# A change to a kernel

A Trainium2 kernel in raw Bass. Each change is traced through the code before it is run; then its result is given, and at the end why.

## The inputs

From the reference program:

~~~python
D_MODEL = 1024
BATCH = 1
SEQ = 1024
DEPTH = 2
DEC_BATCH = 8
DEC_SEQ = 1
PAST_LEN = 2048
PAGE_SIZE = 128
N_MIXERS = 2
HEAD_DIM = 64
RWKV_HEADS = D_MODEL // HEAD_DIM
DECAY_LORA = 64
AAA_LORA = 64
GATE_LORA = 128
N_MIX_VEC = 6
ATT_HEADS = D_MODEL // HEAD_DIM
KV_HEADS = 4
GROUP = ATT_HEADS // KV_HEADS
WINDOW = 128
ATT_BLOCK = 128
ROPE_DIM = HEAD_DIM // 4
ROPE_THETA = 500000.0
D_FF = 4 * D_MODEL
N_RWKV = (DEPTH + N_MIXERS - 1) // N_MIXERS
N_ATTN = DEPTH // N_MIXERS
NORM_EPS = 1e-6
LNX_EPS = 64e-5
N_ADA = 6
kernel_name = 'rwkv7_swa_sink_hybrid_decode_step'
~~~

The reference program's inputs, by name, type and shape:

~~~text
x_prompt: float32 [1, 1024, 1024]
x_sample: float32 [8, 1, 1024]
c_prompt: float32 [1, 1024]
c_sample: float32 [8, 1024]
state_wkv: float32 [1, 8, 16, 64, 64]
state_shift: float32 [1, 8, 1024]
cache_k: float32 [1, 8, 128, 4, 64]
cache_v: float32 [1, 8, 128, 4, 64]
norm1_g: float32 [2, 1024]
norm2_g: float32 [2, 1024]
ada_w: float32 [2, 1024, 6144]
ada_b: float32 [2, 6144]
mlp_up: float32 [2, 1024, 4096]
mlp_down: float32 [2, 4096, 1024]
final_g: float32 [1024]
rw_mix: float32 [1, 6, 1024]
rw_wr: float32 [1, 1024, 1024]
rw_wk: float32 [1, 1024, 1024]
rw_wv: float32 [1, 1024, 1024]
rw_wo: float32 [1, 1024, 1024]
rw_w0: float32 [1, 1024]
rw_w1: float32 [1, 1024, 64]
rw_w2: float32 [1, 64, 1024]
rw_a0: float32 [1, 1024]
rw_a1: float32 [1, 1024, 64]
rw_a2: float32 [1, 64, 1024]
rw_g1: float32 [1, 1024, 128]
rw_g2: float32 [1, 128, 1024]
rw_kk: float32 [1, 1024]
rw_ka: float32 [1, 1024]
rw_rk: float32 [1, 16, 64]
rw_lnx_g: float32 [1, 1024]
rw_lnx_b: float32 [1, 1024]
at_wqkv: float32 [1, 1024, 1536]
at_bqkv: float32 [1, 1536]
at_wo: float32 [1, 1024, 1024]
at_sink: float32 [1, 16]
~~~

## The kernel

This version passes the check below. Parts that the changes do not touch are left out, as marked.

~~~python
from contextlib import ExitStack, contextmanager
import numpy as np
import concourse.bass as bass
from concourse import mybir
F32 = mybir.dt.float32
F32R = mybir.dt.float32r
ALU = mybir.AluOpType
ACT = mybir.ActivationFunctionType
AX = mybir.AxisListType.X
D = 1024
DB = D // 128
SEQ = 1024
DEC = 8
NV = 1 + DEC
TOK = SEQ + DEC
NT = 3
TT = TOK // NT
HD = 64
HEADS = D // HD
C = 64
# ... lines 21 to 24 left out
FF_GROUPS = 4
KV = 4
WIN = 128
# ... lines 28 to 48 left out
def shape_constants():
# ... lines 50 to 59 left out
    partner = np.where(d < 8, p + 8, np.where(d < 16, p - 8, p))
# ... lines 61 to 70 left out
    rot = (d < 16)[:, None]
# ... lines 72 to 78 left out
    def __init__(self, eng, sem, per=0, i=0, base=0):
        self.eng, self.sem, self.n = eng, sem, 0
# ... lines 81 to 101 left out
def build(nc, io):
    with ExitStack() as root:
        net = Net()
        net.nc, net.io, net.done = nc, io, []
        def sb(name, shape, dt=F32):
            return root.enter_context(nc.sbuf_tensor(name, shape, dt))
# ... lines 108 to 125 left out
        with ExitStack() as high:
            panels = 2 * DB * 128
            high.enter_context(nc.sbuf_tensor("below", [128, nc.sbuf_bytes_remaining // 4 - 2 * panels - 6 * TT], F32))
# ... lines 129 to 134 left out
        with ExitStack() as rwkv:
# ... lines 136 to 138 left out
            with ExitStack() as mixed:
# ... lines 140 to 146 left out
                with ExitStack() as lora:
# ... lines 148 to 151 left out
                    with ExitStack() as first:
                        net.s_lateS = nc.alloc_semaphore(name="late_shift")
                        net.X = first.enter_context(nc.sbuf_tensor("X0", [128, DB, TOK], F32))
# ... lines 155 to 173 left out
        with ExitStack() as plain:
            one = [plain.enter_context(nc.sbuf_tensor(f"one{n}", [128, DB, TOK], F32R)) for n in "HL"]
            with ExitStack() as pair:
                two = [pair.enter_context(nc.sbuf_tensor(f"two{n}", [128, DB, TOK], F32R)) for n in "HL"]
# ... lines 178 to 190 left out
class Ada:
    GROUP = 2048
    def __init__(self, net, ctx, tag, slots=4, strips=1, strip=None, ring=None, acc=None, accT=None):
        nc = net.nc
        self.net, self.slots = net, slots
        sem = lambda name: net.semaphore(f"{tag}_{name}")
        self.ring = ctx.enter_context(nc.sbuf_tensor(f"{tag}_ring", [128, slots, self.GROUP], F32)) if ring is None else ring
        self.strips = [ctx.enter_context(nc.sbuf_tensor(f"{tag}_strip{i}", [128, 512], F32))[:] for i in range(strips)] if strip is None else [strip]
        self.acc = ctx.enter_context(nc.psum_tensor(f"{tag}_acc", [128, 512], F32)) if acc is None else acc
# ... lines 200 to 217 left out
    def turn(self, pe, g):
        pe.wait_ge(self.s_strip, g + 2)
        pe.wait_ge(self.s_mod, g + 1)
        strip = self.strips[g % len(self.strips)]
        for r in range(4):
            ins = pe.transpose(self.accT[:, r, :], strip[:, r * 128:(r + 1) * 128], c_(self.net, "ident"))
        ins.then_inc(self.s_accT, 1)
# ... lines 225 to 259 left out
def stage_tail(net, layer):
# ... lines 261 to 269 left out
    LAST = (FF_GROUPS - 1) * DB
# ... lines 271 to 292 left out
    with ExitStack() as ctx:
        def sb(name, shape, dt=F32):
            return ctx.enter_context(nc.sbuf_tensor(f"t{layer}_{name}", shape, dt))
        def sem(name):
            return net.semaphore(f"t{layer}_{name}")
# ... lines 298 to 305 left out
        acc = [bank(f"acc{i}") for i in range(4)]
# ... lines 307 to 316 left out
        if layer == 0:
            net.sems.append(net.s_lateY)
            s_in, s_saved = [sem(f"in{i}") for i in range(5)], [sem(f"saved{t}") for t in range(NT)]
            s_paff, s_padd, s_mod, s_kv = sem("paff"), sem("padd"), sem("mod"), sem("kv")
            ada = Ada(net, ctx, "ada3", slots=1, ring=shared[:, 0:Ada.GROUP].unsqueeze(1), strip=shared[:, 0:512], acc=spare[1], accT=spare[2][:].rearrange("p (r c) -> p r c", r=4))
        else:
# ... lines 323 to 326 left out
            TILES = [(i * 128, 128) for i in range(SEQ // 128)] + [(SEQ, DEC)]
# ... lines 328 to 344 left out
        def place(kind, p):
            flat = lambda x: x[:].rearrange("p b t -> p (b t)")
            if kind == "o" and p < HERE:
                return [x[:, p] for x in (wH, wL)]
            if kind == "o":
                return [flat(x)[:, p * 1024:(p + 1) * 1024].rearrange("p (k m) -> p k m", k=DB) for x in (GH, GL)]
            if (kind, p) in ring_of:
                return [x[:, ring_of[kind, p] % 2] for x in (wH, wL)]
            i = p - LAST - 2 if kind == "d" else DB - 2 + p
            return [flat(x)[:, i * 1024:(i + 1) * 1024].rearrange("p (k m) -> p k m", k=DB) for x in (HH, HL)]
# ... lines 355 to 368 left out
        def _(sp):
# ... lines 370 to 424 left out
            else:
                sp.wait_ge(s_nl, 3 * DB)
                sp.dma_start(fg, io["final_g"].rearrange("(a d) -> a d", a=1).to_broadcast([128, D])).then_inc(s_fg, 16)
                for i, (at, n) in enumerate(TILES):
                    sp.wait_ge(s_fy, 2 * i + 2)
                    to = io["out_y_prompt"][0, at:at + n] if n == 128 else io["out_y_sample"].rearrange("b o d -> (b o) d")
# ... lines 431 to 452 left out
        def _(pe):
# ... lines 454 to 491 left out
            def finish(i):
# ... lines 493 to 496 left out
                for h in range(2):
                    to = spare[2 * (i % 2) + h][:].rearrange("p (q c) -> p q c", q=4)
# ... lines 499 to 898 left out
PROLOGUE = 5
# ... lines 900 to 904 left out
def mlp_rounds():
    half = [[(j, (p,)) for j in range(PROLOGUE)] for p in range(2)]
# ... lines 907 to 910 left out
def stage_last(net):
# ... lines 912 to 918 left out
    R = len(rounds)
    jobs = [("o", m, q) for q in range(4) for m in range(DB)]
    weights, ends, mids, mid_bank = [], {}, [], {}
    def add_down(r, pair, ps, wide):
# ... lines 923 to 925 left out
        units = [(m, s) for s in spans for m in range(DB)] if wide else [(m, s) for m in range(DB) for s in spans]
# ... lines 927 to 971 left out
    turn, before, piece_at = {}, {}, {}
# ... lines 973 to 980 left out
    HALVES = 2 * PROLOGUE
# ... lines 982 to 988 left out
    STEPS = ["norm0", "norm1", "gain", "shift", "T1", "T3", "T2", "T4"] + [f"c{c}" for c in range(7)]
# ... lines 990 to 993 left out
    with ExitStack() as ctx:
        def sb(name, shape, dt=F32):
            return ctx.enter_context(nc.sbuf_tensor(f"t1_{name}", shape, dt))
        def sem(name):
            return net.semaphore(f"t1_{name}")
# ... lines 999 to 1004 left out
        acc = [bank(f"acc{i}") for i in range(4)]
        spare = [bank(f"spare{i}") for i in range(4)]
        TILES = [(i * 128, 128) for i in range(SEQ // 128)] + [(SEQ, DEC)]
# ... lines 1008 to 1013 left out
        def pieces(at, of=area):
            return of[at // 56][:, at % 56 * TQ:(at % 56 + 1) * TQ]
        def combined(p, c, i, low, of=area):
# ... lines 1017 to 1020 left out
        def combined4(p, c, low, of=area):
# ... lines 1022 to 1089 left out
        def _(sp):
# ... lines 1091 to 1137 left out
            for i, (at, n) in enumerate(TILES):
# ... lines 1139 to 1142 left out
                to = io["out_y_prompt"][0, at:at + n] if n == 128 else io["out_y_sample"].rearrange("b o d -> (b o) d")
# ... lines 1144 to 1147 left out
        def _(pool):
            def low(w):
                pool.wait_ge(s_high, w + 1)
                high, to = slot(w)
# ... lines 1152 to 1154 left out
            for m in range(2, DB):
                pool.wait_ge(s_ohigh, m - 1)
                high, to = wo_place(m)
# ... lines 1158 to 1191 left out
        def _(pe):
# ... lines 1193 to 1216 left out
            def product(u):
# ... lines 1218 to 1220 left out
                half = r < HALVES
                pe.wait_ge(s_low, w + 1)
                if name == "P1":
                    out = lead(r, p)
                    if r:
                        pe.wait_ge(s_p1, turn[before[r, p], p] + 1 if r > HALVES else turn[r, ps[0]])
                elif name == "P2":
                    out = second(r, p)
                    if r:
                        pe.wait_ge(s_r11, turn[before[r, p], p] + 1 if r > HALVES else turn[r, ps[0]])
# ... lines 1231 to 1251 left out
            def hidden(u):
# ... lines 1253 to 1258 left out
                if n < 4:
                    pe.wait_ge((s_c21, s_c12)[n % 2], turn[s, ps[0] if n < 2 else ps[-1]] + 1)
# ... lines 1261 to 1267 left out
            def finish(i):
                at, n = TILES[i]
                pe.wait_ge(s_add, added[mids[R][0] + (1 + sum(at + n > z for _, z in FINAL)) * DB - 1])
                if i == 0:
                    pe.wait_ge(s_r11, len(turn))
                if 2 <= i < len(TILES) - 1:
                    left(i - 2, pe.wait_ge)
                for h in range(2):
                    to = out_bank(i, h)[:].rearrange("p (q c) -> p q c", q=4)
# ... lines 1277 to 1297 left out
        def _(act):
# ... lines 1299 to 1365 left out
            def squared(r, p, quad):
                n, x = piece_at[r, p, quad], tile_of(r, p, quad)
                act.wait_ge({"11": s_r11, "22": s_c22, "21": s_c21, "12": s_c12}[quad], turn[r, p] + 1)
# ... lines 1369 to 1453 left out
        def _(dve):
# ... lines 1455 to 1553 left out
            def after(u):
                _, r, name, p = jobs[u]
                n, t, half = turn[r, p], tmp[p], r < HALVES
# ... lines 1557 to 1565 left out
                elif name == "P7":
                    if half:
                        dve.wait_ge(s_u2, n + 1)
                    dve.tensor_tensor(t[3], new, t[2] if half else first, ALU.add).then_inc(s_u3, 1)
                elif name == "P5":
                    dve.wait_ge(s_u3, n + 1)
                    dve.tensor_tensor(t[0] if half else t[3], new, t[3], ALU.add).then_inc(s_c22, 1)
                elif name == "P4":
                    dve.tensor_tensor(t[3] if half else t[0], new, t[3] if half else first, ALU.add).then_inc(s_c21, 1)
# ... lines 1575 to 1666 left out
        self.eng, self.sem, self.n = eng, sem, 0
# ... lines 1668 to 1675 left out
def stage_front(net):
    nc, io = net.nc, net.io
    X, hx = net.X, net.hx
    with ExitStack() as ctx:
        def sb(name, shape, dt=F32):
            return ctx.enter_context(nc.sbuf_tensor(f"f_{name}", shape, dt))
        def sem(name):
            return net.semaphore(f"f_{name}")
# ... lines 1684 to 1689 left out
        wide = ctx.enter_context(nc.psum_tensor("f_wide", [128, NT, 512], F32))
# ... lines 1691 to 1693 left out
        s_zero, s_sig, s_sil, s_csil = sem("zero"), sem("sig"), sem("sil"), sem("csil")
        s_tp, s_free, s_freeA = sem("tp"), sem("free"), sem("freeA")
        s_ss, s_ms, s_root, s_inv, s_diag, s_wide = sem("ss"), sem("ms"), sem("root"), sem("inv"), sem("diag"), sem("wide")
# ... lines 1697 to 1715 left out
        def _(sp):
# ... lines 1717 to 1719 left out
            sp.wait_ge(s_zero, 1)
# ... lines 1721 to 1751 left out
        def _(pe):
            def turn(what):
                n = turns.index(what)
                bank = tp[n % 2]
                if n >= 2:
                    pe.wait_ge(s_free, n - 1)
                    if n - 2 in turn_of.values():
                        pe.wait_ge(s_freeA, turns[n - 2] + 1)
                if what == "param":
                    pe.wait_ge(s_param, 16 * sum(len(t) for t in PARAM_TABLES))
                    for t in range(3):
                        ins = pe.transpose(bank[:, t, :], param_rows[:, t, :], ident)
                    ins.then_inc(s_tp, 1)
                    return
                if what == "c":
                    pe.wait_ge(s_sil, 1)
                    src, m = crow, NV
                elif what == "xs":
                    pe.wait_ge(s_xs, 16)
                    src, m = xsrow, DEC
                elif what == "shift":
                    pe.wait_ge(s_shift, 16)
                    src, m = rows[0:DEC], DEC
                else:
                    pe.wait_ge(s_x[what], 16)
                    src, m = xrow[:, what, :], 128
                for b in range(DB):
                    ins = pe.transpose(bank[:, b, 0:m], src[:, b * 128:(b + 1) * 128], ident[0:m, 0:m])
                ins.then_inc(s_tp, 1)
# ... lines 1781 to 1817 left out
        def _(act):
# ... lines 1819 to 1834 left out
            act.wait_ge(s_zero, 3)
            act.activation(junk[0:DEC], xsrow, ACT.Square, accum_out=ss[0:DEC, DB:DB + 1]).then_inc(s_ss, 1)
            for t in range(DB):
                act.wait_ge(s_x[t], 16)
                act.wait_ge(s_ss, t + 1)
                act.activation(junk[:], xrow[:, t, :], ACT.Square, accum_out=ss[:, t:t + 1]).then_inc(s_ss, 1)
# ... lines 1841 to 1869 left out
        def _(dve):
# ... lines 1871 to 1886 left out
            def mean(h):
                dve.wait_ge(s_ss, 5 + 4 * h)
# ... lines 1889 to 1908 left out
            dve.memset(param_rows[:], 0.0).then_inc(s_zero, 1)
            dve.memset(ss[:], 0.0).then_inc(s_zero, 1)
            dve.memset(csil[:], 0.0).then_inc(s_zero, 1)
# ... lines 1912 to 1915 left out
            dve.wait_ge(s_zero, 3)
# ... lines 1917 to 1971 left out
        sem = lambda name: net.semaphore(f"{tag}_{name}")
# ... lines 1973 to 1998 left out
def stage_loras(net):
    nc, io = net.nc, net.io
    with ExitStack() as ctx:
        def sb(name, shape, dt=F32):
            return ctx.enter_context(nc.sbuf_tensor(f"lora_{name}", shape, dt))
        def sem(name):
            return net.semaphore(f"lora_{name}")
# ... lines 2006 to 2010 left out
        acc = ctx.enter_context(nc.psum_tensor("lora_accg", [128, NT, 512], F32))
# ... lines 2012 to 2014 left out
        s_w2, s_acc, s_in, s_used = sem("w2"), sem("acc"), sem("inner"), sem("used")
# ... lines 2016 to 2070 left out
        def _(pe):
# ... lines 2072 to 2095 left out
            def second(b):
                pe.wait_ge(s_w2, 64)
                pe.wait_ge(s_in, 2 * NT)
# ... lines 2099 to 2130 left out
            pe.wait_ge(s_in, 3 * NT)
# ... lines 2132 to 2145 left out
        def _(act):
# ... lines 2147 to 2161 left out
            for n in range(NT):
                act.wait_ge(s_acc, n + 1)
                act.activation(inner[64:128, n * TT:(n + 1) * TT], ps[64:128, n, 0:TT], ACT.Copy).then_inc(s_in, 1)
            for n in range(NT):
                act.activation(inner[0:64, n * TT:(n + 1) * TT], ps[0:64, n, 0:TT], ACT.Tanh).then_inc(s_in, 1)
# ... lines 2167 to 2177 left out
            for n in range(NT):
                act.wait_ge(s_acc, NT + n + 1)
                act.activation(innerg[:, n * TT:(n + 1) * TT], acc[:, n, 0:TT], ACT.Sigmoid).then_inc(s_in, 1)
# ... lines 2181 to 2230 left out
def stage_kvr(net):
# ... lines 2232 to 2234 left out
    with ExitStack() as ctx:
        def sb(name, shape, dt=F32):
            return ctx.enter_context(nc.sbuf_tensor(f"kvr_{name}", shape, dt))
        def sem(name):
            return net.semaphore(f"kvr_{name}")
# ... lines 2240 to 2260 left out
        acc = ctx.enter_context(nc.psum_tensor("kvr_acc", [128, NT, 512], F32))
# ... lines 2262 to 2268 left out
        s_sq, s_ss, s_m, s_inv, s_exp = sem("sq"), sem("ss"), sem("max"), sem("inv"), sem("exp")
# ... lines 2270 to 2454 left out
        def _(pe):
            def squares(q):
# ... lines 2457 to 2461 left out
                ins.then_inc(s_ss, 1)
# ... lines 2463 to 2473 left out
            def turn(q):
                s = q % 2
                pe.wait_ge(s_free, (V0 + q) * NT + NT)
                if q == 0:
                    pe.wait_ge(s_Mev, DB)
                    pe.wait_ge(s_m, DB)
                else:
                    pe.wait_ge(s_tev, 3 * q)
                for h in range(2):
                    for i in range(4):
                        t = (4 * h + i) * 128
                        ins = pe.transpose(tb[h][:, i, :], v[:, s, t:t + 128], ident)
                    ins.then_inc(s_t, 1)
                pe.transpose(ps[0:DEC, 2, 0:128], v[:, s, SEQ:TOK], ident).then_inc(s_t, 1)
# ... lines 2488 to 2586 left out
        def _(act):
# ... lines 2588 to 2656 left out
            for p in range(NP):
# ... lines 2658 to 2696 left out
                if p == R0 + 3:
                    act.wait_ge(s_zst[1], 16)
                    for i in range(4):
                        to = ZX[:, 1, 1024 * i:1024 * i + 1024].rearrange("p (c t) -> p c t", t=C)
                        act.dma_start(to, net.sT[8 + 2 * i:10 + 2 * i].rearrange("c b p t -> p (c b) t")).then_inc(s_XT[1], 16)
# ... lines 2702 to 2716 left out
        def _(dve):
# ... lines 2718 to 2724 left out
            def chain_a(q):
# ... lines 2726 to 2740 left out
                dve.wait_ge(s_ss, q + 1)
# ... lines 2742 to 2843 left out
class Samples:
    ROWS = HD // NCH
    LINKS = 9
    def __init__(self, net, ctx):
# ... lines 2848 to 2851 left out
        sem = lambda name: net.semaphore(f"step_{name}")
        self.rows = sb("rows", [5 * DEC, D])
        self.vec = sb("vec", [128, 6, HD])
        self.S = sb("S", [128, HD, HD])
        self.t1, self.t2, self.t3 = (sb(n, [128, self.ROWS, HD]) for n in ("t1", "t2", "t3"))
        self.sa, self.y = sb("sa", [128, self.ROWS]), sb("y", [128, HD])
        self.s_S, self.s_t, self.s_tev = sem("S"), sem("t"), sem("tev")
        self.s_rows, self.s_vec, self.s_dv, self.s_out = sem("rows"), sem("vec"), sem("dv"), sem("out")
        self.s_var, self.s_root, self.s_inv, self.s_n, self.s_yT, self.s_kept = sem("var"), sem("root"), sem("inv"), sem("n"), sem("yT"), sem("kept")
    def turn(self, pe, banks):
        for n in range(2):
            for q in range(4):
                ins = pe.transpose(banks[n][0:5 * DEC, q, :], self.net.step_cols[:, 4 * n + q, :], c_(self.net, "ident"))
            ins.then_inc(self.s_t, 1)
# ... lines 2866 to 2876 left out
    def state(self, sp, i):
        rows = HD // 4
        sp.dma_start(self.S[:, bass.ds(i * rows, rows), :], self.net.io["state_wkv"][0][:, :, bass.ds(i * rows, rows), :].rearrange("s h i j -> (s h) i j")).then_inc(self.s_S, 16)
    def step(self, dve, c, part):
# ... lines 2881 to 2885 left out
        S, t1, t2, t3, sa, y = self.S[:, rows, :], self.t1[:], self.t2[:], self.t3[:], self.sa[:], self.y[:, rows]
# ... lines 2887 to 2903 left out
    def store(self, sp):
        sp.wait_ge(self.s_dv, NCH * self.LINKS + 1)
        sp.dma_start(self.net.io["out_wkv_sample"][0].rearrange("s h i j -> (s h) i j"), self.S[:]).then_inc(self.s_out, 16)
        sp.wait_ge(self.s_out, 16)
    def normal(self, dve):
        y, sq, one, two = self.y[:], self.t1[:].rearrange("p r d -> p (r d)")[:, 0:HD], self.sa[:, 0:1], self.sa[:, 1:2]
# ... lines 2910 to 2916 left out
        dve.tensor_scalar(two, two, 1.0 / HD, LNX_EPS, ALU.mult, ALU.add).then_inc(self.s_var, 1)
# ... lines 2918 to 2934 left out
def stage_scan(net):
    nc, io = net.nc, net.io
    Q = DB // 2
    BODY = 4
    with ExitStack() as ctx:
        def sb(name, shape, dt=F32):
            return ctx.enter_context(nc.sbuf_tensor(f"c_{name}", shape, dt))
        def sem(name):
            return net.semaphore(f"c_{name}")
# ... lines 2944 to 2949 left out
        S, U = sb("S", [128, DB, HD]), sb("U", [128, DB, HD])
# ... lines 2951 to 2967 left out
        s_zero, s_ld, s_ldV = sem("zero"), [sem("ld0"), sem("ld1")], [sem("ldV0"), sem("ldV1")]
        s_next = sem("next")
        s_U, s_SA, s_D, s_Y, s_G, s_Gev = sem("U"), sem("SA"), sem("D"), sem("Y"), sem("G"), sem("Gev")
        s_Uev, s_SAev, s_sum, s_S = sem("Uev"), sem("SAev"), sem("sum"), sem("S")
# ... lines 2972 to 3004 left out
        def _(sp):
            def load(i, s, first):
                two = i * 2 + s
                if not first:
                    sp.wait_ge(s_G, two * 4 - 4)
                for c in () if first and s == 0 else range(2):
                    for n, src in enumerate((net.sBt, net.sKt)):
                        for h in range(2):
                            sp.dma_start(BK[s][at(h), :, c, at(n ^ h)], src[:, at(h), bass.ds(two * 2 * C + c * C, C)].rearrange("b p t -> p b t")).then_inc(s_ld[s], 16)
                if not first:
                    sp.wait_ge(s_Y, two * 2 + 1)
# ... lines 3016 to 3018 left out
                sp.dma_start(Z[:, s].rearrange("p c b t -> p (c b) t"), net.sT[bass.ds(two * 2, 2)].rearrange("c b p t -> p (c b) t")).then_inc(s_ldV[s], 16)
                values(sp, two, s, (1,) if first and s == 0 else range(2))
# ... lines 3021 to 3066 left out
        def _(pe):
            both = [(b, h) for b in range(DB) for h in range(2)]
            def mm(out, lhsT, rhs, k, m, start, stop):
                return pe.matmul(out, lhsT, rhs, start=start, stop=stop, skip_group_check=True, tile_position=(64 * k, 64 * m))
            def grams(c, k, i, half):
                s, cc = k // 2, k % 2
                if half == 0 and cc == 0 and c:
                    pe.wait_ge(*loaded(s, i))
                pe.wait_ge(s_Gev, c * 4 + half * 2 + 2)
                for b, h in both[8 * half:8 * half + 8]:
                    ins = mm(pG[h][:, b - 4 * half, :], BK[s][at(h), b, cc, :], AR[s][at(h), b, :, cc, :], h, 0, True, True)
# ... lines 3078 to 3088 left out
            def chunk(c, k, i, last):
                s, cc, g = k // 2, k % 2, k % 2
                def outer(first):
                    for q in range(Q):
                        for b, h in ((2 * q, 0), (2 * q + 1, 1)) if first else ((2 * q, 1), (2 * q + 1, 0)):
                            ins = mm(pY[at(b % 2), b - b % 2 + h, :], AR[s][at(h), b, 1, cc, :], S[at(h), b, :], h, b % 2, first and q == 0, False)
# ... lines 3095 to 3100 left out
                for b, h in both:
                    ins = mm(pU[at(h), b, :], AR[s][at(h), b, 0, cc, :], S[at(h), b, :], h, h, False, True)
# ... lines 3103 to 3128 left out
                turn(c, k, last)
                if not last:
                    values_in((k + 1) % BODY)
            def turn(c, k, last):
                pe.wait_ge(s_yn, c + 2)
                for q in range(Q):
                    if q == Q - 1 and not last:
                        pe.wait_ge(s_Gev, c * 4 + 10)
                        if k % 2 == 1:
                            pe.wait_ge(*loaded_V((k + 1) // 2 % 2, (c + 1) // BODY))
                    ins = pe.transpose(pT[:, q, :], Y[:, (k - Y_LAG) % BODY, q, :], ident)
                ins.then_inc(s_yT, 1)
# ... lines 3141 to 3143 left out
            smp.turn(pe, two_banks)
# ... lines 3145 to 3150 left out
            for n, bank in enumerate((quarters(pD), pK[0])):
                for q in range(4):
                    ins = pe.transpose(bank[0:HD, q, :], S[:, 4 * n + q, :], ident)
                ins.then_inc(s_T, 1)
            for k in range(Y_LAG):
                pe.wait_ge(s_yTe, NCH + k + 1)
                turn(NCH + k, k, True)
# ... lines 3158 to 3160 left out
        def _(act):
# ... lines 3162 to 3180 left out
            def turned(c, k, i, to=s_yst):
                e = (k - Y_LAG) % BODY
                slot, place = e // 2, e % 2
# ... lines 3184 to 3188 left out
                act.activation(Yt[:, slot, :, place, :].rearrange("p (q h) t -> p q h t", h=2), pT.rearrange("p q (h t) -> p q h t", h=2), ACT.Copy).then_inc(s_yTe, 1)
                if place == 1:
                    act.wait_ge(s_yTe, c + 2)
                    act.dma_start(net.sYc[:, :, bass.ds(c * C, 2 * C)].rearrange("b p t -> p b t"), Yt[:, slot].rearrange("p b c t -> p b (c t)")).then_inc(to[slot], 16)
# ... lines 3193 to 3216 left out
        def _(dve):
            dve.sem_inc(s_Y, Y0)
            dve.memset(yv[:], 1.0).then_inc(s_ydv, 1)
            dve.memset(S[:], 0.0).then_inc(s_zero, 1)
            dve.wait_ge(s_zero, 1)
# ... lines 3222 to 3226 left out
            def masked(c, g, half):
                dve.wait_ge(s_G, c * 2 + half + 1)
                b = slice(4 * half, 4 * half + 4)
                for h in range(2):
                    dve.tensor_tensor(Gm[:, g, h, b].rearrange("p b i t -> p b (i t)"), pG[h][:], mask, ALU.mult).then_inc(s_Gev, 1)
            def work(c, k, i, last):
# ... lines 3233 to 3241 left out
                dve.tensor_tensor(S[:], pD[:], S[:], ALU.add).then_inc(s_sum, 1)
# ... lines 3243 to 3245 left out
                for half in range(2):
                    b = slice(4 * half, 4 * half + 4)
                    dve.tensor_tensor(S[:, b], S[:, b], net.pend[:, b, bass.ds(c, 1)].to_broadcast([128, 4, HD]), ALU.mult).then_inc(s_S, 1)
                dve.wait_ge(smp.s_S, i * 16 + 16)
                dve.wait_ge(smp.s_vec, 96)
                for part in range(3):
                    smp.step(dve, c, part)
# ... lines 3253 to 3267 left out
            for half in range(2):
                masked(0, 0, half)
# ... lines 3270 to 3281 left out
def stage_attention(net):
    nc, io = net.nc, net.io
    TILES = SEQ // 128
    STEPS = KV * TILES
    UNITS = DB * NT
    SLOTS = 3
    with ExitStack() as ctx:
        def sb(name, shape, dt=F32):
            return ctx.enter_context(nc.sbuf_tensor(f"a_{name}", shape, dt))
        def sem(name):
            return net.semaphore(f"a_{name}")
        X, HH, HL, raw, wH, wL = net.X, net.HH, net.HL, net.raw, net.wH, net.wL
# ... lines 3294 to 3299 stand in the diff
        qd, pd = sb("qd", [128, DEC, 2, 2, 4]), sb("pd", [128, DEC, 2, 2, 4])
        KT = sb("KT", [128, 2, 2, 128])
        ST, PTs, R, diag = sb("ST", [128, 128]), sb("PTs", [128, 128]), sb("R", [128, WIN + 1]), sb("diag", [128, 128])
        mx1, nm1, es1, den1, sink1 = (sb(n, [128, 1]) for n in ("mx1", "nm1", "es1", "den1", "sink1"))
        o = sb("o", [128, 128])
        krow, ksrow = KT[:, 0].rearrange("p i w -> p (i w)"), KT[0:DEC, 1].rearrange("p i w -> p (i w)")
        ck, cv = (x.rearrange("p a t -> p (a t)")[:, 0:DEC * KV * HD].rearrange("p (s c) -> p s c", s=DEC) for x in (Q[:, 0:2], cs[:]))
        pS = [ctx.enter_context(nc.psum_tensor(f"a_pS{i}", [128, 4, 256], F32)) for i in range(2)]
        pT = ctx.enter_context(nc.psum_tensor("a_pT", [128, 4, 2, 128], F32))
        pO = ctx.enter_context(nc.psum_tensor("a_pO", [128, 2, 128], F32))
        acc = ctx.enter_context(nc.psum_tensor("a_acc", [128, 512], F32))
        flat = lambda x: x[:].rearrange("p a b -> p (a b)")
        banks = [acc[:], flat(pS[0])[:, 0:512], flat(pS[0])[:, 512:1024]]
# ... lines 3313 to 3319 stand in the diff
        s_qz, s_qd, s_pd, s_sink, s_cache = sem("qz"), sem("qd"), sem("pd"), sem("sink"), [sem("ck"), sem("cv")]
        s_kt, s_ktev, s_ss, s_ST, s_R, s_soft, s_e1, s_P1, s_PT1, s_pt1, s_o1, s_f = (sem(n) for n in ("kt", "ktev", "ss", "ST", "R", "soft", "e1", "P1", "PT1", "pt1", "o1", "f"))
        ident, ones = c_(net, "ident"), c_(net, "ones")
        at = PARAM_AT["at_bqkv"]
        third = [slice(t * TT, (t + 1) * TT) for t in range(NT)]
        LAST = KV - 1
        net.retire()
        block = ctx.enter_context(nc.Block())
        def group(n):
            return n // TILES, n % TILES
        def low_key(t):
# ... lines 3331 to 3336 stand in the diff
                return (6 * k + 6 + t,)
            return (6 * k + 8 + t,) if k < LAST and t <= 3 else ()
        @block.sync
        def _(sp):
            def partner(j):
# ... lines 3342 to 3370 stand in the diff
            sp.wait_ge(s_tvev, 4)
# ... lines 3372 to 3381 stand in the diff
            weights(5)
            for p in range(2, DB):
                partner(p + 2)
                weights(p + 4)
            sp.wait_ge(s_rot, DB + 2)
            sp.wait_ge(s_s, LAST * TILES)
            sp.wait_ge(s_qd, 2 * KV)
            for i, (x, name) in enumerate(((ck, "cache_k"), (cv, "cache_v"))):
                sp.dma_start(x, io[name][0].rearrange("s w k d -> w s (k d)")).then_inc(s_cache[i], 16)
            sp.wait_ge(s_out, 96)
            for s in range(2):
# ... lines 3393 to 3399 stand in the diff
            for s in range(DEC):
                pool.dma_start(sink1[s * HEADS:(s + 1) * HEADS, :], io["at_sink"].rearrange("a h -> h a")).then_inc(s_sink, 16)
            def sink(n):
                k, _ = group(n)
                col = sinks[:, 4 * k:4 * k + 4].rearrange("p (j a) -> p a j", a=2)
                pool.tensor_copy(S[:, n % SLOTS, :, 256:257].rearrange("p (a j) o -> p a (j o)", a=2), col).then_inc(s_sk, 1)
            def low(p):
# ... lines 3407 to 3419 stand in the diff
                    pool.wait_ge(s_e, n + 1)
                    sink(n + SLOTS)
                if k < LAST and t in (0, 3) and 2 * k + 4 + t // 3 < DB + 2:
                    low(2 * k + 4 + t // 3)
            pool.wait_ge(s_low, DB)
# ... lines 3425 to 3431 left out
        def _(pe):
# ... lines 3433 to 3442 left out
            def k_rows():
                pe.wait_ge(s_rot, 2)
# ... lines 3445 to 3466 left out
            def scores(n):
                k, t = group(n)
                first, lo = max(t - 1, 0) * 128, low_key(t)
                if n >= 2:
                    pe.wait_ge(s_m, n - 1)
                if t == 0 and k % 2 == 0:
                    pe.wait_ge(s_kd[k // 2], 64)
                if n == 1:
                    pe.wait_ge(s_kev, 2)
                pe.wait_ge(s_rot, 2 * k + 4)
                for j in range(2):
                    for a in range(2):
                        r = slice(64 * a, 64 * a + 64)
                        ins = pe.matmul(pS[n % 2][:, 2 * a + j, lo:256], Q[r, (2 * k + j) % 4, t * 128:t * 128 + 128], Kd[r, k, first:first + 256 - lo],
                                        start=True, stop=True, skip_group_check=True, tile_position=(64 * a, 0))
                ins.then_inc(s_s, 1)
            def turn(n):
                k, t = group(n)
                pe.wait_ge(s_P, n + 1)
                if n:
                    pe.wait_ge(s_pt, n)
                else:
                    pe.wait_ge(s_tvev, 4)
                for g in range(4):
                    for j in range(1 if t == 0 else 2):
                        lo = low_key(t) + 128 * j
                        ins = pe.transpose(pT[:, g, j, :], S[:, n % SLOTS, g, lo:lo + 128], ident)
                ins.then_inc(s_t, 1)
            def values(n):
# ... lines 3496 to 3502 left out
                for g in range(4):
                    a, i = g // 2, g % 2
                    for j in range(blocks):
                        ins = pe.matmul(pO[64 * a:64 * a + 64, i, :], Vt[:, t - blocks + 1 + j, k * HD:(k + 1) * HD], PT[:, g, j, :], start=(j == 0), stop=(j == blocks - 1), skip_group_check=True, tile_position=(0, 64 * a))
                ins.then_inc(s_o, 1)
            def turn_cache(s):
                if s == 0:
                    pe.wait_ge(s_cache[0], 16)
# ... lines 3511 to 3516 left out
            def sample_scores(s):
                pe.wait_ge(s_ktev, s + 1)
                if s == 0:
                    pe.wait_ge(s_qd, 2 * KV)
                for i in range(2):
                    c = 256 + s * HEADS + i * 8
                    ins = pe.matmul(acc[:, c:c + 8], KT[:, s % 2, i, :], qd[:, s, i].rearrange("p h g -> p (h g)"), start=True, stop=True, skip_group_check=True)
                ins.then_inc(s_ss, 1)
            turn_v(0)
            turn_v(1)
            for u in range(8):
# ... lines 3528 to 3569 stand in the diff
                act.wait_ge(s_raw[p % 2], 16 * (p // 2))
                act.wait_ge(s_done, NT * (p - 1))
                act.activation(wH[:, p % 2], raw[:, p % 2], ACT.Copy).then_inc(s_high, 1)
            def evict(u):
                p, t = u // NT, u % NT
# ... lines 3575 to 3581 left out
            def exps(n):
                s, lo = n % SLOTS, low_key(n % TILES)
                act.wait_ge(s_nm, n + 1)
                for g in range(4):
                    x = S[:, s, g, lo:257]
# ... lines 3587 to 3601 left out
            def cache_turned(s):
# ... lines 3603 to 3605 left out
                if s >= 2:
                    act.wait_ge(s_ss, s - 1)
# ... lines 3608 to 3622 left out
            for n in range(STEPS):
                k, t = group(n)
                two = (2 * t, 2 * t + 1) if k == LAST and t < 4 else None
                if n + 1 < STEPS:
                    exps(n + 1)
                for u in units_before(n):
# ... lines 3629 to 3655 stand in the diff
                dve.wait_ge(s_r, 2 * j + 2)
                dve.tensor_tensor(x, x, y, ALU.add).then_inc(s_rot, 1)
            def queries(k):
                i, h, s = k // 2, k % 2, 2 * k % 4
                dve.wait_ge(s_rot, 2 * k + 4)
                for a in range(2):
                    dve.tensor_copy(qd[64 * h:64 * h + 64, :, i, h, a::2].rearrange("p s j -> p j s"), Q[64 * a:64 * a + 64, s:s + 2, SEQ:TOK]).then_inc(s_qd, 1)
            def masked(n):
                s, lo = n % SLOTS, low_key(n % TILES)
                dve.wait_ge(s_s, n + 1)
                if n >= SLOTS:
                    dve.wait_ge(s_t, n - SLOTS + 1)
                m = mask[:, lo:256].unsqueeze(1).to_broadcast([128, 4, 256 - lo])
                dve.scalar_tensor_tensor(out=S[:, s, :, lo:256], in0=pS[n % 2][:, :, lo:256], scalar=SCALE, in1=m, op0=ALU.mult, op1=ALU.add).then_inc(s_m, 1)
                dve.wait_ge(s_m, n + 1)
                dve.wait_ge(s_sk, n + 1)
                dve.tensor_reduce(nm[:, s], S[:, s, :, lo:257], AX, ALU.max, negate=True).then_inc(s_nm, 1)
            def normal(n):
                s, lo = n % SLOTS, low_key(n % TILES)
# ... lines 3675 to 3677 left out
                x = S[:, s, :, lo:256]
                dve.tensor_tensor(x, x, den[:, s].unsqueeze(2).to_broadcast([128, 4, 256 - lo]), ALU.mult).then_inc(s_P, 1)
            ch = Chain(dve, s_soft)
            for j in range(4):
                rope(j)
            dve.wait_ge(s_qz, 1)
            queries(0)
            dve.wait_ge(s_in, 32)
            masked(0)
            for n in range(STEPS):
                k, t = group(n)
# ... lines 3689 to 3713 stand in the diff
            ch.link(dve.tensor_tensor(o[:], o[:], acc[:, 0:128], ALU.add))
            for h in range(2):
                for a in range(2):
                    of = o[64 * h:64 * h + 64].rearrange("p (s i b j a) -> p i b j a s", s=DEC, i=2, b=2, j=2)[:, :, h, :, a]
                    to = X[64 * a:64 * a + 64].rearrange("p (i b j) t -> p i b j t", i=2, b=2)[:, :, h, :, SEQ:TOK]
                    dve.tensor_copy(to, of).then_inc(s_f, 1)
            dve.wait_ge(s_f, 4)
            dve.wait_ge(s_x, STEPS)
_OUTS = [("y_prompt", (1, SEQ, D)), ("y_sample", (DEC, 1, D)), ("wkv_prompt", (1, 1, HEADS, HD, HD)), ("wkv_sample", (1, DEC, HEADS, HD, HD)),
         ("shift_prompt", (1, 1, D)), ("shift_sample", (1, DEC, D)), ("k_prompt", (1, 1, WIN, KV, HD)), ("k_sample", (1, DEC, WIN, KV, HD)),
         ("v_prompt", (1, 1, WIN, KV, HD)), ("v_sample", (1, DEC, WIN, KV, HD))]
def layout(nc, inputs):
    arrays, io = {}, {}
    for name, a in {**inputs, **shape_constants()}.items():
        a = np.ascontiguousarray(a)
        arrays[f"in_{name}"] = a
        io[name] = nc.dram_tensor(f"in_{name}", a.shape, F32, kind="ExternalInput").ap()
    for name, shape in _OUTS:
        io["out_" + name] = nc.dram_tensor(f"out_{name}", shape, F32, kind="ExternalOutput").ap()
# ... lines 3733 to 3741 left out
~~~

## The check

Each version is built for the chip and then run in the instruction-level simulator with its race detector on. The run must end, and the outputs must be finite and agree with the reference within bounds. A version can fail by a data race, a semaphore race, a deadlock, NaN or inf, wrong values, a read of memory that it has not written, or a refusal by the build. The simulator fills memory that was never written with NaN and refuses most reads of bytes that still belong to an earlier tile.

## Change 1, to the kernel above

~~~diff
--- before.py
+++ after.py
@@ -3294,6 +3294,7 @@
         Q, Kd, Vt = sb("Q", [128, 4, TOK]), sb("Kd", [128, KV, TOK]), sb("Vt", [128, TILES + 1, KV * HD])
         part, cs = sb("part", [128, TOK]), sb("cs", [128, 2, TOK])
         S, PT = sb("S", [128, SLOTS, 4, 257]), sb("PT", [128, 4, 2, 128])
+        parts = [part[:], S[:].rearrange("p s g c -> p (s g c)")[:, 4 * 257:4 * 257 + TOK]]
         mask, sinks = sb("mask", [128, 256]), sb("sinks", [128, HEADS])
         nm, den = sb("nm", [128, SLOTS, 4]), sb("den", [128, SLOTS, 4])
         ksmp, vsmp = sb("ksmp", [128, 2, DEC]), sb("vsmp", [128, 2, DEC])
@@ -3313,7 +3314,7 @@
         tb = [pT[:, 2 * i:2 * i + 2].rearrange("p g j c -> p (g j) c") for i in range(2)]
         rows = flat(pS[1])
         s_raw, s_high, s_low, s_done, s_q = [sem("raw0"), sem("raw1")], sem("high"), sem("low"), sem("done"), sem("q")
-        s_part, s_cs, s_in, s_kd, s_zero, s_r, s_rot = sem("part"), sem("cs"), sem("in"), [sem("kd0"), sem("kd1")], sem("zero"), sem("r"), sem("rot")
+        s_part, s_cs, s_in, s_kd, s_zero, s_r, s_rot = [sem("part0"), sem("part1")], sem("cs"), sem("in"), [sem("kd0"), sem("kd1")], sem("zero"), sem("r"), sem("rot")
         s_tv, s_tvev, s_vt, s_vtev, s_krow, s_kev, s_out, s_ks, s_vs = sem("tv"), sem("tvev"), sem("vt"), sem("vtev"), sem("krow"), sem("kev"), sem("out"), sem("ks"), sem("vs")
         s_s, s_m, s_sk, s_nm, s_e, s_dr, s_P = sem("s"), sem("m"), sem("sk"), sem("nm"), sem("e"), sem("dr"), sem("P")
         s_t, s_pt, s_o, s_x = sem("t"), sem("pt"), sem("o"), sem("x")
@@ -3331,6 +3332,10 @@
             return 128 if t == 0 else 0
         def roped(j):
             return X[:, 2 + j, :] if j < 2 else Q[:, (j - 2) % 4, :]
+        def place(j):
+            return 1 if j in (1, 3) else 0
+        def landed(j):
+            return 64 * (j // 2 + 1 if j < 4 else j - 1)
         def units_before(n):
             k, t = group(n)
             if t >= TILES - 2 and k < LAST - 1:
@@ -3342,29 +3347,30 @@
                 x = roped(j)
                 if j >= 2:
                     sp.wait_ge(s_q, 3 * (j - 1))
-                if j >= 1:
-                    sp.wait_ge(s_rot, j)
+                if j >= 2:
+                    sp.wait_ge(s_rot, j - 1 if j < 4 else j)
                 for h in range(2):
                     for a in range(2):
                         to, of = 64 * h + 8 * a, 64 * h + 8 - 8 * a
-                        sp.dma_start(part[to:to + 8], x[of:of + 8]).then_inc(s_part, 16)
+                        sp.dma_start(parts[place(j)][to:to + 8], x[of:of + 8]).then_inc(s_part[place(j)], 16)
             def weights(p):
                 if p >= 4:
                     sp.wait_ge(s_low, p - 3)
                 w = panel_of(io["at_wqkv"][0], p * 128) if p < DB else panel_of(io["at_wo"][0], (p - DB) * 128)
                 sp.dma_start(raw[:, p % 2], w).then_inc(s_raw[p % 2], 16)
-            sp.wait_ge(s_zero, 1)
+            sp.wait_ge(s_zero, 2)
             partner(0)
+            partner(1)
             for i in range(2):
                 sp.dma_start(cs[:, i, :], io["const_wide"][:, (1 + i) * TOK:(2 + i) * TOK]).then_inc(s_cs, 16)
             weights(2)
             weights(3)
             sp.dma_start(mask[:], io["const_mask"]).then_inc(s_in, 16)
             sp.dma_start(sinks[:], io["at_sink"].to_broadcast([128, HEADS])).then_inc(s_in, 16)
-            partner(1)
             for i in range(2):
                 if i:
                     partner(2)
+                sp.wait_ge(s_rot, i + 1)
                 for h in range(2):
                     for a in range(2):
                         sp.dma_start(Kd[64 * a:64 * a + 64, 2 * i + h, :], X[64 * h:64 * h + 64, 2 + i, :]).then_inc(s_kd[i], 16)
@@ -3372,10 +3378,10 @@
             sp.wait_ge(s_vtev, 2)
             sp.dma_start(io["out_v_prompt"][0, 0].rearrange("w k d -> w (k d)"), Vt[:, TILES - 1, :]).then_inc(s_out, 16)
             sp.dma_start(io["out_v_sample"][0, :, WIN - 1].rearrange("s k d -> s (k d)"), Vt[0:DEC, TILES, :]).then_inc(s_out, 16)
+            partner(3)
             sp.wait_ge(s_kev, 2)
             sp.dma_start(io["out_k_prompt"][0, 0].rearrange("w k d -> w (k d)"), krow).then_inc(s_out, 16)
             sp.dma_start(io["out_k_sample"][0, :, WIN - 1].rearrange("s k d -> s (k d)"), ksrow).then_inc(s_out, 16)
-            partner(3)
             for name in ("k", "v"):
                 sp.dma_start(io[f"out_{name}_sample"][0, :, 0:WIN - 1].rearrange("s w k d -> s (w k d)"), io[f"cache_{name}"][0, :, 1:WIN].rearrange("s w k d -> s (w k d)")).then_inc(s_out, 16)
             weights(4)
@@ -3393,7 +3399,8 @@
                 sp.wait_ge(s_raw[s], 16 * (DB // 2 + 1))
         @block.gpsimd
         def _(pool):
-            pool.memset(part[:], 0.0).then_inc(s_zero, 1)
+            for x in parts:
+                pool.memset(x, 0.0).then_inc(s_zero, 1)
             for v in range(2):
                 pool.tensor_copy(vsmp[:, v, :], X[:, v, SEQ:TOK]).then_inc(s_vs, 1)
             pool.memset(qd[:], 0.0).then_inc(s_qz, 1)
@@ -3407,13 +3414,15 @@
                 pool.wait_ge(s_high, p - 1)
                 pool.tensor_tensor(wL[:, p % 2], raw[:, p % 2], wH[:, p % 2].bitcast(F32), ALU.subtract).then_inc(s_low, 1)
             pool.wait_ge(s_in, 32)
-            for n in range(SLOTS):
-                sink(n)
+            sink(0)
             pool.wait_ge(s_rot, 2)
             for i in range(2):
                 pool.tensor_copy(ksmp[:, i, :], X[:, 2 + i, SEQ:TOK]).then_inc(s_ks, 1)
             low(2)
             low(3)
+            pool.wait_ge(s_rot, 4)
+            for n in range(1, SLOTS):
+                sink(n)
             for n in range(STEPS):
                 k, t = group(n)
                 if n + SLOTS < STEPS:
@@ -3528,42 +3537,49 @@
                 unit(u)
                 if u == 5:
                     k_rows()
+            def sample_values(half):
+                pe.wait_ge(s_pt1, 1)
+                pe.wait_ge(s_cache[1], 16)
+                for s in range(DEC // 2 * half, DEC // 2 * half + DEC // 2):
+                    for i in range(2):
+                        c = s * HEADS + i * 8
+                        ins = pe.matmul(acc[:, c:c + 8], cv[:, s, i * 128:i * 128 + 128], PTs[:, c:c + 8], start=True, stop=True, skip_group_check=True)
+                ins.then_inc(s_o1, 1)
             scores(0)
             scores(1)
             for n in range(STEPS):
                 k, t = group(n)
                 two = (2 * t, 2 * t + 1) if k == LAST and t < 4 else None
-                for u in units_before(n):
+                units = units_before(n)
+                for u in units:
                     unit(u)
+                if k == LAST and 1 <= t <= 4:
+                    sample_scores(2 * t - 1)
                 if two:
                     turn_cache(two[0])
+                if not units and n + 2 < STEPS:
+                    scores(n + 2)
+                if n == STEPS - 1:
+                    sample_values(0)
                 if n:
                     values(n - 1)
-                if n + 2 < STEPS:
+                if units and n + 2 < STEPS:
                     scores(n + 2)
                 if two:
                     sample_scores(two[0])
                     turn_cache(two[1])
-                turn(n)
-                if two:
-                    sample_scores(two[1])
                 if (k, t) == (LAST, 4):
                     pe.wait_ge(s_ST, 1)
                     pe.wait_ge(s_pd, 2)
                     pe.matmul(acc[:, WIN:WIN + 1], pd[:].rearrange("p s i h g -> p (s i h g)"), ones[:, 0:1], start=True, stop=True, skip_group_check=True)
                     pe.transpose(acc[:, 0:WIN], ST[:], ident).then_inc(s_R, 1)
-                if n == STEPS - 1:
+                if (k, t) == (LAST, 6):
                     pe.wait_ge(s_P1, 2)
                     pe.matmul(acc[:, 384:512], ones, diag[:], start=True, stop=True, skip_group_check=True)
                     pe.transpose(acc[:, 256:384], R[:, 0:WIN], ident).then_inc(s_PT1, 1)
+                turn(n)
+            sample_values(1)
             values(STEPS - 1)
-            pe.wait_ge(s_pt1, 1)
-            pe.wait_ge(s_cache[1], 16)
-            for s in range(DEC):
-                for i in range(2):
-                    c = s * HEADS + i * 8
-                    ins = pe.matmul(acc[:, c:c + 8], cv[:, s, i * 128:i * 128 + 128], PTs[:, c:c + 8], start=True, stop=True, skip_group_check=True)
-            ins.then_inc(s_o1, 1)
         @block.scalar
         def _(act):
             def high(p):
@@ -3629,27 +3645,27 @@
                     evict(u)
                 if two:
                     cache_turned(two[0])
+                if (k, t) == (LAST, 4):
+                    act.wait_ge(s_ss, DEC)
+                    act.activation(ST[:], acc[:, 256:384], ACT.Copy).then_inc(s_ST, 1)
                 if n:
                     out(n - 1)
                 if two:
                     cache_turned(two[1])
+                if (k, t) == (LAST, 6):
+                    act.wait_ge(s_PT1, 1)
+                    act.activation(PTs[:], acc[:, 256:384], ACT.Copy).then_inc(s_pt1, 1)
                 turned(n)
                 if (k, t) == (LAST, 4):
-                    act.wait_ge(s_ss, DEC)
-                    act.activation(ST[:], acc[:, 256:384], ACT.Copy).then_inc(s_ST, 1)
-                if (k, t) == (LAST, 5):
                     act.wait_ge(s_soft, 4)
                     act.activation(R[:], R[:], ACT.Exp, bias=nm1[:], accum_out=den1[:]).then_inc(s_e1, 1)
                     act.activation(es1[:], sink1[:], ACT.Exp, bias=nm1[:]).then_inc(s_e1, 1)
-                if n == STEPS - 1:
-                    act.wait_ge(s_PT1, 1)
-                    act.activation(PTs[:], acc[:, 256:384], ACT.Copy).then_inc(s_pt1, 1)
             out(STEPS - 1)
         @block.vector
         def _(dve):
             def rope(j):
-                x, y = roped(j), part[:]
-                dve.wait_ge(s_part, 64 * (j + 1))
+                x, y = roped(j), parts[place(j)]
+                dve.wait_ge(s_part[place(j)], landed(j))
                 dve.wait_ge(s_cs, 32)
                 dve.tensor_tensor(y, y, cs[:, 1, :], ALU.mult).then_inc(s_r, 1)
                 dve.tensor_tensor(x, x, cs[:, 0, :], ALU.mult).then_inc(s_r, 1)
@@ -3689,25 +3705,25 @@
                 if n + 1 < STEPS:
                     masked(n + 1)
                 normal(n)
-                if k < LAST and t in (1, 4):
-                    rope(2 * k + 4 + t // 4)
-                if k < LAST and t == 4:
+                if k < LAST and t in (1, 5):
+                    rope(2 * k + 4 + t // 5)
+                if k < LAST and t == 5:
                     queries(k + 1)
-                if (k, t) == (LAST, 5):
+                if (k, t) == (LAST, 4):
                     dve.wait_ge(s_R, 1)
                     ch.link(dve.tensor_scalar(R[:], acc[:, 0:WIN + 1], SCALE, None, ALU.mult))
                     ch.link(dve.tensor_reduce(mx1[:], R[:], AX, ALU.max))
                     dve.wait_ge(s_sink, DEC * 16)
                     ch.link(dve.tensor_tensor(mx1[:], mx1[:], sink1[:], ALU.max))
                     ch.link(dve.tensor_scalar(nm1[:], mx1[:], -1.0, None, ALU.mult))
-                if (k, t) == (LAST, 6):
+                if (k, t) == (LAST, 5):
                     dve.wait_ge(s_e1, 2)
                     ch.link(dve.tensor_tensor(den1[:], den1[:], es1[:], ALU.add))
                     ch.link(dve.reciprocal(den1[:], den1[:]))
                     dve.tensor_scalar(R[:], R[:], den1[:], None, ALU.mult).then_inc(s_P1, 1)
                     dve.wait_ge(s_P1, 1)
                     dve.tensor_scalar(diag[:], ident, R[:, WIN:WIN + 1], None, ALU.mult).then_inc(s_P1, 1)
-            dve.wait_ge(s_o1, 1)
+            dve.wait_ge(s_o1, 2)
             new = vsmp[:].rearrange("p i s -> p s i").unsqueeze(3).to_broadcast([128, DEC, 2, 8])
             dve.wait_ge(s_vs, 2)
             ch.link(dve.tensor_tensor(o[:].rearrange("p (s i c) -> p s i c", s=DEC, i=2), acc[:, 384:512].rearrange("p (s i c) -> p s i c", s=DEC, i=2), new, ALU.mult))
~~~

### Trace

1. Hunks in order.
 - `parts` is new: `part` plus 1032 columns of S from column 1028.
 - `s_part` becomes two semaphores.
 - `place` and `landed` are new.
 - `partner` waits change, `partner(1)` moves to the front, and the Kd loads gain `s_rot` waits.
 - `partner(3)` moves above the `s_kev` wait.
 - Pool memsets both parts, and `sink(1)`, `sink(2)` move behind `s_rot` 4.
 - PE: `scores(n + 2)` goes before `values` when no units exist; odd `sample_scores` move to the next step; the R and PT1 blocks move; `sample_values` is split in halves.
 - ACT: the ST, R and PTs blocks move.
 - DVE: `rope` uses the new parts; rope(5), (7), (9) move from t=4 to t=5; softmax moves one step earlier; `s_o1` target becomes 2.

2. Extent of `parts[1]`. A slot of S is 4*257 = 1028 columns and TOK is 1032, so the alias covers 1028..2059: slot 1 and four columns of slot 2. S has 3084 columns. `sink(0)` reaches at most 3*257+256 = 1027, so slot 0 is clear.

3. Can a score or sink write land in the alias while rope still uses it? The last user is rope(3), whose add raises `s_rot` to 4. Pool has `pool.wait_ge(s_rot, 4)` before `sink(1)`. `masked(1)` waits `s_s` 2, and `scores(1)` waits `s_rot` 2*0+4 = 4. `masked(2)` comes later still. Both writers are ordered after the add.

4. Uninitialised rows: partner DMAs fill rows 0-15 and 64-79; the others come from `for x in parts: pool.memset`, two increments, and SP waits `s_zero` 2 before any partner. DVE gets that order through `s_part`. Other rows stay zero under the multiply.

5. `landed` by hand. Place 0 takes j=0,2,4,5,6..., place 1 takes j=1,3. j=0: 64; j=1: 64; j=2: 128; j=3: 128; j=4: 64*3 = 192, the third user of place 0; j=5: 256; j=9: 512, the eighth. All agree.

6. Could increments of two partners on one semaphore mix? partner(2) waits `s_rot` 1 (rope(0) finished, so 64 were observed); partner(3) waits `s_rot` 2; partner(4) waits 4, beyond rope(2)'s 3; partner(5) waits 5. Each buffer has one load in flight, so neither its counts nor its bytes overlap. X rows 2 and 3 need no `s_q`, as the `j >= 2` guard already had it.

7. Kd loads. The removed order was partner(1) waiting `s_rot` 1 and partner(2) waiting 2. The new `sp.wait_ge(s_rot, i + 1)` gives 1 and 2 before reading X[2] and X[3].

8. partner(3) no longer follows `s_kev`. `scores(1)` keeps its own `s_kev` 2 wait for pS[1]. For pS[0], `scores(0)` has `s_rot` 4, which implies `s_q` 6, so units 0-5 are evicted. Which bank units 6 and 7 use is in omitted lines; no fault can be shown there.

9. Does the pool's new wait close a cycle? Rope(3) needs partner(3): `s_q` 6, `s_rot` 2, `s_tvev` 4, `s_vtev` 2. The first two panels need no `low`, and `low(2)`, `low(3)` precede the wait. DVE reaches rope(3) before `masked(0)`, so nothing there asks for `s_sk` 2. No cycle appears.

10. Rope at t=5. rope(5) at n=5 needs `s_q` 12; units 8-11 run at n=0..3. `scores(8)` runs at n=6 and waits `s_rot` 6, reached at the end of DVE n=5; DVE's own `masked(6)` needs `s_s` 7, issued at PE n=4. At the last change, `scores(24)` at n=22 needs `s_rot` 10; rope(9) is at n=21 and needs `s_q` 24, with unit 23 at n=19. `queries(3)` at n=21 still precedes the cache loads through `s_qd` 8.

11. Early `scores(n + 2)`: it waits `s_m` n+1, so `masked(n)` has left pS[n%2]. `masked(n)` needs `s_t` n-2, that is turn(n-3), and exists before values(n-1) is required. No mutual wait.

12. Sample scores. At n=25 PE runs sample_scores(1), waiting `s_ktev` 2 from ACT n=24, then turn_cache(2). ACT `cache_turned(3)` waits `s_ss` 2, already given by sample_scores(1). At n=27 `cache_turned(7)` waits 6; scores 0-5 are issued by then. At n=28 sample_scores(7) brings `s_ss` to 8.

13. n=28 across engines. ACT does exps(29), needing masked(29) at the head of DVE n=28, which needs scores(29) from PE n=27. ACT then waits `s_ss` 8, copies ST, does out(27) and turned(28). PE does sample_scores(7), scores(30), values(27), waits `s_ST`, writes acc, raises `s_R`, then turn(28), which needs normal(28), placed before DVE's `s_R` wait. DVE gives four links, meeting `s_soft` 4. `s_pd` 2: Pool needs `s_e` 29, from exps(28) at ACT n=27, and `s_low` 8; the pd lines themselves are left out. No hang on printed lines.

14. The acc bank, where the Trainium skill's PSUM page says two engines on one bank and quadrant at once raise an error. ACT reads ST while PE works in pS and pO, since PE's next acc write waits `s_ST`. DVE reads acc[0:129]; PE's next acc write at n=30 waits `s_P1` 2, after those reads. ACT's PTs copy ends before `sample_values`, which waits `s_pt1`. Closed each time.

15. n=29..31: DVE n=29 waits `s_e1` 2, raised at the end of ACT n=28. PE n=30 waits `s_P1` 2 from DVE n=29. ACT n=30: out(29) follows values(29), then PTs, then turned(30); PE sends PT1 before turn(30). At n=31 sample_values(0) writes columns 0..63, and the second half 64..127. The start flags clear bits only, so acc[384:512] keeps its data.

16. The final DVE wait `s_o1` 2 matches two increments, and its acc reads come after the last acc matmul.

17. Nothing printed breaks. The riskiest new access is the part alias in S slots 1 and 2, closed by `pool.wait_ge(s_rot, 4)` and the `s_rot` wait in `scores`. A residual doubt is the bank of unit 7 in step 8. The forecast is a pass.

Verdict before the run: it passes the check (chance of passing: 83 in 100).

### Result

The version passed the check. It also gave the right result on a Trainium2 chip.

## Why change 1 passed

A near version failed with a data race:

~~~text
PsumBankConflict: PSUM bank conflict (core 0): Activation READ(a_acc) and the earlier PE WRITE(a_acc) both use PSUM bank 7, partitions 0-31, and nothing orders them: the earlier instruction is PE instruction #11919 and engine Activation is only synchronized with PE instructions through #11917.
Prior Instruction I-21461 :  PE Matmult out=[dt.float32@a_acc_set+280:[[512, 128], [1, 8]]] in=[dt.float32@a_qd_set+24:[[128, 128], [1, 8]], dt.float32@a_KT_set+384:[[512, 128], [1, 128]]] start_tensor_calc=True stop_tensor_calc=True tile_size=(128, 128) tile_position=(0, 0)  update:S[a_ss]++1
[cut]
~~~

From that version to this one:

~~~diff
--- before.py
+++ after.py
@@ -3554,8 +3554,8 @@
                 for u in units:
                     unit(u)
+                if k == LAST and 1 <= t <= 4:
+                    sample_scores(2 * t - 1)
                 if two:
                     turn_cache(two[0])
-                if k == LAST and 1 <= t <= 4:
-                    sample_scores(2 * t - 1)
                 if not units and n + 2 < STEPS:
                     scores(n + 2)
~~~

A place that is easy to break is the `a_acc` bank in the last group, where PE now runs `sample_scores(2 * t - 1)` one step later. For t = 1 (n = 25) the passing order is `sample_scores(1)`, then `turn_cache(two[0])`, which is `turn_cache(2)`. A wait on that turn therefore also covers the scores issued before it; the Trainium skill's TensorE page says matmuls complete in program order.

The near version put the turn first. The PE write it names, `a_acc_set+280` with `a_qd_set+24`, fits `c = 256 + s * HEADS + i * 8` at s = 1, i = 1: the last matmul of `sample_scores(1)`, #11919. Activation is synchronized only through #11917, likely the last transpose of `turn_cache(2)`. The reader is likely `cache_turned(2)`, whose `act.wait_ge(s_ss, s - 1)` asks for 1 and so covers `sample_scores(0)` alone.

The rule, from the PSUM page and the message, is that two engines on one bank and quadrant must be ordered, whatever the columns. In the other direction, `pe.wait_ge(s_ktev, s + 1)` holds each score back until, going by the names, ACT has copied that sample's turn out of PSUM; the line that raises `s_ktev` is left out.

The trace in hindsight. The forecast was right. The forecast does not rest on the decisive reason, though: step 14 checked the `a_acc` bank for the ST copy, the DVE reads and the PTs copy, and left out ACT's cache reads against the delayed scores. Step 12 has the right PE order, `sample_scores(1)` then `turn_cache(2)`, but uses it for semaphore counts and not for the bank.

Steps 8 and 13 lean partly on left-out lines: the bank of unit 7 and the pd lines. The pass shows no fault there in the simulator; the right result on the chip is one more run, not a proof of order.

To carry over. When a matmul into a shared PSUM bank is moved past another PE instruction, check which PE instruction the other engine's wait covers before it reads that bank, even if the columns differ.
